# A change to a kernel

A Trainium2 kernel in Tile for eight cores. Each change is traced through the code before it is run; then its result is given, and at the end why.

## The inputs

From the reference program:

~~~python
D_MODEL = 1024
BATCH = 1
SEQ = 256
DEPTH = 1
GRID_W = 64
D_MIX = D_MODEL
HEAD_DIM = 64
N_Q_HEADS = 8
N_KV_HEADS = 2
GQA_GROUP = N_Q_HEADS // N_KV_HEADS
ATTN_W = N_Q_HEADS * HEAD_DIM
KV_W = N_KV_HEADS * HEAD_DIM
LRU_W = D_MIX - ATTN_W
LRU_BLOCKS = 8
LRU_BW = LRU_W // LRU_BLOCKS
LRU_C = 8.0
CONV_W = 4
CONV_PAD_L = 2
ROPE_THETA = 10000.0
ROPE_HALF = HEAD_DIM // 2
Q_BLOCK = 128
N_EXPERTS = 32
TOP_K = 4
D_FF = D_MODEL
SWIGLU_ALPHA = 1.702
SWIGLU_LIMIT = 7.0
MOE_BLOCK = 256
NORM_EPS = 1e-5
IN_W = ATTN_W + 2 * KV_W + 2 * LRU_W
kernel_name = 'hybrid_attn_rglru_moe_encoder'
_drawn_inputs = setup_float32
def setup_float32(seed: int = 0) -> dict:
    key = jax.random.key(0)
    ks = jax.random.split(key, 32)
    f32 = jnp.float32
    L = DEPTH
    def nrm(k, shape, fan_in):
        return jax.random.normal(k, shape, f32) * (fan_in ** -0.5)
    def gain(k, shape):
        return 1.0 + 0.05 * jax.random.normal(k, shape, f32)
    def bias(k, shape, s=0.01):
        return s * jax.random.normal(k, shape, f32)
    u = jax.random.uniform(ks[10], (L, 2, LRU_W), f32, minval=0.9, maxval=0.999)
    sgm = u ** (1.0 / LRU_C)
    lru_lam = jnp.log(sgm) - jnp.log1p(-sgm)
    return {
        'x': jax.random.normal(ks[0], (BATCH, SEQ, D_MODEL), f32),
        'norm1_g': gain(ks[1], (L, D_MODEL)),
        'w_in': nrm(ks[2], (L, D_MODEL, IN_W), D_MODEL),
        'q_norm_g': gain(ks[3], (L, HEAD_DIM)),
        'k_norm_g': gain(ks[4], (L, HEAD_DIM)),
        'conv_w': nrm(ks[5], (L, CONV_W, LRU_W), CONV_W),
        'conv_b': bias(ks[6], (L, LRU_W)),
        'lru_wa': nrm(ks[7], (L, 2, LRU_BLOCKS, LRU_BW, LRU_BW), LRU_BW),
        'lru_ba': bias(ks[8], (L, 2, LRU_W), 0.1),
        'lru_wi': nrm(ks[9], (L, 2, LRU_BLOCKS, LRU_BW, LRU_BW), LRU_BW),
        'lru_bi': bias(ks[11], (L, 2, LRU_W), 0.1),
        'lru_lam': lru_lam,
        'attn_out_g': gain(ks[12], (L, ATTN_W)),
        'lru_out_g': gain(ks[13], (L, LRU_W)),
        'w_out': nrm(ks[14], (L, D_MIX, D_MODEL), D_MIX),
        'norm2_g': gain(ks[15], (L, D_MODEL)),
        'w_router': nrm(ks[16], (L, D_MODEL, N_EXPERTS), D_MODEL),
        'b_router': bias(ks[17], (L, N_EXPERTS)),
        'w_gate': nrm(ks[18], (L, N_EXPERTS, D_MODEL, D_FF), D_MODEL),
        'b_gate': bias(ks[19], (L, N_EXPERTS, D_FF)),
        'w_up': nrm(ks[20], (L, N_EXPERTS, D_MODEL, D_FF), D_MODEL),
        'b_up': bias(ks[21], (L, N_EXPERTS, D_FF)),
        'w_down': nrm(ks[22], (L, N_EXPERTS, D_FF, D_MODEL), D_FF),
        'b_down': bias(ks[23], (L, N_EXPERTS, D_MODEL)),
        'final_g': gain(ks[24], (D_MODEL,)),
    }
def setup_float32(seed=0):
    import zlib
    import numpy as np
    out = dict(_drawn_inputs(seed))
    spreads = {}
    factors = {'b_gate': 8.0, 'b_up': 23.963, 'b_down': 8.0}
    for name, (base, spread) in spreads.items():
        noise = np.random.default_rng([zlib.crc32(name.encode()), seed]).standard_normal(out[name].shape)
        drawn = base * np.exp(spread * noise) if base else spread * noise
        out[name] = __import__('jax').numpy.asarray(drawn.astype(out[name].dtype))
    for name, factor in factors.items():
        out[name] = (out[name] * factor).astype(out[name].dtype)
    return out
def setup_inputs():
    return {k: jnp.asarray(v).astype(jnp.bfloat16) for k, v in setup_float32(0).items()}
~~~

## The kernel

This version passes the check below. Parts that the changes do not touch are left out, as marked.

~~~python
import math
import numpy as np
import ml_dtypes
import concourse.bass as bass
from concourse import mybir
BF = mybir.dt.bfloat16
FH = mybir.dt.float16
F32 = mybir.dt.float32
ALU = mybir.AluOpType
ACT = mybir.ActivationFunctionType
AX = mybir.AxisListType
GROUPS = [list(range(8))]
CAP = 128
RING = 50
OUTST = 4
def input_shard_spec():
    c = ("core_a", "core_b", "hbm")
    return {
        "conv_w": (None, None, c),
        "conv_b": (None, c),
        "lru_wa": (None, None, c, None, None),
        "lru_wi": (None, None, c, None, None),
# ... lines 23 to 36 left out
def _consts():
# ... lines 38 to 43 left out
    cs = np.concatenate([np.cos(ang), np.sin(ang)], 1).astype(np.float32)
    p = np.arange(128)
    rot = np.zeros((128, 128))
    for m in range(128):
        if m % 32 < 16:
            rot[m + 16, m] = -1.0
        else:
            rot[m - 16, m] = 1.0
    blk64 = (p[:, None] // 64 == p[None, :] // 64) * 1.0
    b4 = (p[:, None] % 64 // 2 == p[None, :] % 64 // 2) * 1.0
# ... lines 54 to 60 left out
    cb = np.concatenate([rot, blk64, sel2, utri, iota1, b4, ind], 1).astype(bf)
    return np.eye(128).astype(bf), cs, cb
def kernel(tc, ins, outs):
    nc = tc.nc
    out = outs[0]
    id_np, cs_np, cb_np = _consts()
    id_d = nc.inline_tensor(id_np, name="const_ident")
    cs_d = nc.inline_tensor(cs_np, name="const_rope")
    cb_d = nc.inline_tensor(cb_np, name="const_tab")
    pid = nc.partition_id()
    kvh = pid // 4
    V, S, G, T = nc.vector, nc.scalar, nc.gpsimd, nc.tensor
    EACT = mybir.EngineType.Activation
    def rsqrt(dst, src, scale, bias, post=0.0):
        S.activation(dst, src, ACT.Ln, scale=scale, bias=bias)
        S.activation(dst, dst, ACT.Exp, scale=-0.5, bias=post)
    with tc.sbuf_pool(name="const", bufs=1) as cp, tc.sbuf_pool(name="wring", bufs=RING) as wp, \
            tc.sbuf_pool(name="work", bufs=1) as sp:
        sync, act, pool = nc.sync, nc.scalar, nc.gpsimd
        eps = cp.tile([128, 4], F32, name="eps")
        V.memset(eps[:, 0:1], 1e-5)
        V.memset(eps[:, 1:2], 1e-30)
        V.memset(eps[0:64, 2:3], math.log(0.125))
        V.memset(eps[64:128, 2:3], 0.0)
        V.memset(eps[:, 3:4], 1e-6)
        mhalf = cp.tile([128, 1], F32, name="mhalf")
        V.memset(mhalf[:], -0.5)
        ones = cp.tile([128, 128], BF, name="ones")
        V.memset(ones[:], 1.0)
        xn = sp.tile([128, 2, 1024], BF, name="xn")
        win = sp.tile([128, 8, 384], BF, name="win")
        wsrc = ins["w_in"][0].rearrange("(k p) n -> p k n", p=128)
        def load_win(o, base, idx):
# ... lines 94 to 111 stand in the diff
        sel2 = cb[:, 256:258]
        utri, iota1, b4 = [cb[:, 258 + i * 128:386 + i * 128] for i in range(3)]
        ind5 = cb[:, 642:1154]
        Ra = sp.tile([8, 128], BF, name="Ra")
        Rb = sp.tile([3, 128], BF, name="Rb")
        g2r = sp.tile([8, 128], BF, name="g2r")
        pool.dma_start(out=Ra[0:4, 0:64], in_=ins["conv_w"][0])
# ... lines 119 to 128 stand in the diff
        wo = sp.tile([128, 8, 128], BF, name="wo")
        for h in range(2):
            sync.dma_start(out=wo[64 * (1 - h):64 * (1 - h) + 64, :, :],
                           in_=ins["w_out"][0, 512 * h:512 * h + 512, :].rearrange("(r p) n -> p r n", p=64))
        xs = sp.tile([128, 2, 128], BF, name="xs")
        sync.dma_start(out=xs[:], in_=ins["x"][0].rearrange("(p c) n -> p c n", c=2)[:, :, bass.ds(pid * 128, 128)])
        wrb = sp.tile([128, 32], BF, name="wrb")
        sync.dma_start(out=wrb[:], in_=ins["w_router"][0])
        brb = sp.tile([128, 32], BF, name="brb")
        sync.dma_start(out=brb[:], in_=ins["b_router"][0, :].partition_broadcast(128))
        sync.dma_start(out=g2r[:], in_=ins["norm2_g"][0, :].rearrange("(k p) -> k p", p=128))
        gfb = sp.tile([128, 256], BF, name="gfb")
        bgu = sp.tile([128, 4, 2, 2, 128], BF, name="bgu")
        V.memset(bgu[:], 0.0)
        V.memset(bgu[0:5, :, 1, :, :], 1.0)
        bdn = sp.tile([4, 1024], BF, name="bdn")
        wt = {}
        hist = []
        def load_small(dst, src):
            return lambda: sync.dma_start(out=dst, in_=src)
        fg = ins["final_g"]
        small = [load_small(bdn[:], ins["b_down"][0])]
        for i, kk in enumerate(("b_gate", "b_up")):
            for hf in range(2):
                small.append(load_small(bgu[0:4, :, i, hf, :], ins[kk][0].rearrange("e (h j f) -> h j e f", h=2, j=4)[hf]))
        for hf in range(2):
            small.append(load_small(gfb[hf * 64:hf * 64 + 64, :],
                                    bass.AP(fg.tensor if isinstance(fg, bass.AP) else fg, hf * 512,
                                            [[0, 32], [256, 2], [1, 256]])))
        def load_w(dst, src, outst=OUTST):
            d = sync.dma_start(out=dst, in_=src)
            if len(hist) >= outst:
                tc.add_manual_dep(d.ins, hist[-outst].ins.name,
                                  mybir.DependencyInfo(mybir.DependencyClass.Sync, mybir.DependencyReason.DATA))
            hist.append(d)
        order = [(0, "w_gate"), (0, "w_up")]
        for e in range(1, 4):
            order += [(e, "w_gate"), (e - 1, "w_down"), (e, "w_up")]
        order.append((3, "w_down"))
        for e, k in order:
            if True:
                for j in range(8):
                    w = wp.tile([128, 1024], BF, name="wt", tag="wt")
                    wt[e, k, j] = w
                    if e < 3 or k != "w_down":
                        load_w(w[:], ins[k][0, e, 128 * j:128 * j + 128, :])
                        if len(hist) > 4 and small:
                            small.pop(0)()
        for hf in range(2):
            for j in range(8):
                load_w(wt[3, "w_down", j][:, hf * 512:hf * 512 + 512],
                       ins["w_down"][0, 3, 128 * j:128 * j + 128, hf * 512:hf * 512 + 512], 7)
        ev1f = sp.tile([128, 8, 132], F32, name="ev1f")
        ev1 = ev1f[:].bitcast(FH)
        ev2f = sp.tile([128, 8, 194], F32, name="ev2f")
        ev2 = ev2f[:].bitcast(BF)
        ev3 = sp.tile([128, 8, 256], BF, name="ev3")
        ev4 = sp.tile([128, 8, 256], BF, name="ev4")
        def xchg(dst, src, kind, stream=None):
            with tc.collective(replica_groups=GROUPS, shared_outs=[dst], sems=1, stream=stream or dst.name) as cc:
# ... lines 189 to 299 stand in the diff
            V.tensor_mul(qr[:], t2[lo, :], fac[lo, :])
            V.tensor_mul(kr[:], t2[hi, :], fac[hi, :])
            gt = q.tile([64, 256], F32, name="gt")
            V.tensor_copy(gt[:], hG[:])
            gx = q.tile([64, 256], F32, name="gx")
# ... lines 305 to 397 stand in the diff
                tc.sbuf_pool(name="rt", bufs=1) as rt:
            B = {}
            for tag in ("gu00", "gu01", "gu10", "gu11", "m1", "m0", "y0", "y1"):
                B[tag] = pp.tile([128, 512], F32, name=tag, tag=tag)
                V.memset(B[tag][:], 0.0)
            def b4d(tag):
                return B[tag][:].rearrange("p (a b) -> p a b", a=4)
            def bbf(tag):
                return B[tag][:].bitcast(BF)
            lgs = rt.tile([128, 66], F32, name="lgs")
            V.tensor_reduce(lgs[:], ev2f[:, :, 128:194].rearrange("p r f -> p f r"), AX.X, ALU.add)
            r2 = rt.tile([128, 2], F32, name="r2")
            rsqrt(r2[:], lgs[:, 64:66], 1.0 / 1024, eps[:, 0:1])
            lg = rt.tile([128, 2, 32], F32, name="lg")
            m8 = rt.tile([128, 2, 8], F32, name="m8")
            nmx = rt.tile([128, 2], F32, name="nmx")
            ex = rt.tile([128, 2, 32], F32, name="ex")
            em = rt.tile([128, 2, 32], F32, name="em")
            sme = rt.tile([128, 2], F32, name="sme")
            gts = rt.tile([128, 2, 4], F32, name="gts")
            mk = rt.tile([128, 2, 4], BF, name="mk")
            for c in range(2):
                V.scalar_tensor_tensor(lg[:, c, :], lgs[:, 32 * c:32 * c + 32], r2[:, c:c + 1], brb[:], ALU.mult, ALU.add)
                V.max(m8[:, c, :], lg[:, c, :])
                V.tensor_scalar(mk[:, c, :], lg[:, c, bass.ds(pid * 4, 4)], m8[:, c, 3:4], None, ALU.is_ge)
            pos = B["m0"][:, 0:8].rearrange("p (c e) -> p c e", c=2)
            T.matmul(pos[:, 0, :], utri, mk[:, 0, :], start=True, stop=True)
            T.matmul(pos[:, 1, :], utri, mk[:, 1, :], start=True, stop=False)
            T.matmul(pos[:, 1, :], ones[:], mk[:, 0, :], start=False, stop=True)
            cntp = B["m1"][0:1, 0:4]
            for c in range(2):
                T.matmul(cntp, ones[:, 0:1], mk[:, c, :], start=(c == 0), stop=(c == 1))
            cnt = rt.tile([1, 4], mybir.dt.int32, name="cnt")
            V.tensor_scalar(cnt[:], cntp, 1.0, float(CAP), ALU.max, ALU.min)
            pm = rt.tile([128, 2, 4], F32, name="pm")
            V.scalar_tensor_tensor(pm[:], pos, 1.0, mk[:], ALU.add, ALU.mult)
            Pm = rt.tile([128, 4, 2, CAP], BF, name="Pm")
            for e in range(4):
                for c in range(2):
                    V.tensor_scalar(Pm[:, e, c, :], iota1, pm[:, c, e:e + 1], r2[:, c:c + 1], ALU.is_equal, ALU.mult)
            V.tensor_scalar_mul(nmx[:], m8[:, :, 0], -1.0)
            for c in range(2):
                S.activation(ex[:, c, :], lg[:, c, :], ACT.Exp, bias=nmx[:, c:c + 1])
                V.scalar_tensor_tensor(em[:, c, :], lg[:, c, :], m8[:, c, 3:4], ex[:, c, :], ALU.is_ge, ALU.mult,
                                       accum_out=sme[:, c:c + 1])
            V.reciprocal(sme[:], sme[:])
            gb = rt.tile([128, 2, 4], BF, name="gb")
            for c in range(2):
                V.tensor_scalar_mul(gts[:, c, :], em[:, c, bass.ds(pid * 4, 4)], sme[:, c:c + 1])
            V.tensor_copy(gb[:], gts[:])
            Pg = rt.tile([128, 4, 2, CAP], BF, name="Pg")
            for e in range(4):
                for c in range(2):
                    G.tensor_scalar(Pg[:, e, c, :], iota1, pm[:, c, e:e + 1], gts[:, c, e:e + 1], ALU.is_equal, ALU.mult)
            gT = rt.tile([4, 2, 128], BF, name="gT")
            PgT = rt.tile([128, 4, 2, 128], BF, name="PgT")
            send = [rt.tile([128, 2, 512], BF, name=f"send{h}") for h in range(2)]
            ident8 = rt.tile([128, 128], BF, name="ident8")
            G.tensor_scalar_mul(ident8[:], ident[:], 0.125)
# ... lines 457 to 463 stand in the diff
            yTs, xgs, gus, ggs, sgs, hs_, yss = {}, {}, {}, {}, {}, {}, {}
            def gather(e):
                xg = xgs[e] = rt.tile([128, 8, CAP], BF, name=f"xg{e}")
                for hb in range(2):
                    pg_ = b4d(f"m{hb}")
# ... lines 469 to 477 stand in the diff
                kn = ("w_gate", "w_up")[i]
                ps = [b4d(f"gu{i}{hf}") for hf in range(2)]
                for hf in range(2):
                    T.matmul(ps[hf].shape_from_register(reg2[e]), bgu[:, e, i, hf, :],
                             ind5.rearrange("p (a b) -> p a b", a=4).shape_from_register(reg2[e]),
                             start=True, stop=False, skip_group_check=True)
                for k in range(8):
                    for hf in range(2):
                        for fc in range(4):
                            f = hf * 4 + fc
                            T.matmul(ps[hf][:, fc, :].shape_from_register(reg1[e]), wt[e, kn, k][:, f * 128:(f + 1) * 128],
                                     xgs[e][:, k, :].shape_from_register(reg1[e]),
                                     start=False, stop=(k == 7), skip_group_check=True)
                gus[e, i] = ps
                for hf in range(2):
                    if i == 0:
                        gg = ggs[e, hf] = q.tile([128, 4, CAP], BF, name=f"gg{hf}")
                        V.tensor_scalar_min(gg[:], ps[hf], 7.0)
                        sg = sgs[e, hf] = q.tile([128, 4, CAP], BF, name=f"sg{hf}")
                        S.activation(sg[:], gg[:], ACT.Sigmoid, scale=1.702)
                        V.tensor_mul(sg[:], sg[:], gg[:])
                    else:
                        if hf == 0:
                            hs_[e] = q.tile([128, 8, CAP], BF, name="h")
                        uu = ggs[e, hf]
                        V.tensor_scalar(uu[:], ps[hf], 8.0, -6.0, ALU.min, ALU.max)
                        V.tensor_mul(hs_[e][:, hf * 4:hf * 4 + 4, :], uu[:], sgs[e, hf][:])
            def down_a(e):
                yT = yTs[e] = q.tile([128, 8, CAP], BF, name="yT")
                ps = [b4d(f"y{hf}") for hf in range(2)]
                for hf in range(2):
                    for dc in range(4):
                        d = (hf * 4 + dc) * 128
                        for k in range(8):
                            T.matmul(ps[hf][:, dc, :].shape_from_register(reg1[e]), wt[e, "w_down", k][:, d:d + 128],
                                     hs_[e][:, k, :].shape_from_register(reg1[e]), start=(k == 0), stop=(k == 7),
                                     skip_group_check=True)
                S.copy(yT[:, 0:4, :], ps[0])
                V.tensor_copy(yT[:, 4:8, :], ps[1])
            def down_b(e):
                ys = yss[e] = rt.tile([128, 1024], BF, name=f"ys{e}")
                yt = bbf("y0")
                for dc in range(8):
                    T.transpose(yt[:, dc * 128:dc * 128 + 128], yTs[e][:, dc, :], ident[:])
                S.copy(ys[:, 0:512], yt[:, 0:512])
                V.tensor_copy(ys[:, 512:1024], yt[:, 512:1024])
            def gates_t():
                for c in range(2):
                    gtp = bbf("m1")[0:4, 0:128]
                    T.transpose(gtp, gb[:, c, :], ident[:])
                    S.copy(gT[:, c, :], gtp)
                for e in range(4):
                    pt_ = bbf(f"m{e % 2}")[:, 0:256].rearrange("p (c t) -> p c t", c=2)
                    for c in range(2):
                        T.transpose(pt_[:, c, :], Pg[:, e, c, :], ident[:])
                    S.copy(PgT[:, e, :, :], pt_)
# ... lines 534 to 537 left out
            def comb(hf, part):
                b = hf * 512
                for c in range(2):
                    if part == 0:
                        tag = f"m{c}" if hf == 0 else f"gu0{c}"
                        cm = cms[hf, c] = B[tag]
                        T.matmul(cm[:], ident8[:], ev2[:, 4 * hf:4 * hf + 4, c * 128:(c + 1) * 128], start=True, stop=False)
                        T.matmul(cm[:], gT[:, c, :], bdn[:, b:b + 512], start=False, stop=False)
                    for e in ((0, 1), (2,))[part]:
                        T.matmul(cms[hf, c][:], PgT[:, e, c, :], yss[e][:, b:b + 512], start=False, stop=False)
            def last(hf):
                b = hf * 512
                S.copy(ys[:, b:b + 256], y[hf][:, 0:256])
                V.tensor_copy(ys[:, b + 256:b + 512], y[hf][:, 256:512])
                for c in range(2):
                    T.matmul(cms[hf, c][:], PgT[:, 3, c, :], ys[:, b:b + 512], start=False, stop=True)
                S.copy(send[hf][:, 0, :], cms[hf, 0][:])
                V.tensor_copy(send[hf][:, 1, :], cms[hf, 1][:])
            def a2a(hf):
                hh = slice(hf * 64, hf * 64 + 64)
                xchg(ev3[hh], send[hf][:].rearrange("p c (q f) -> p (c q) f", q=2),
                     dict(rearrange="R (S a) b c -> S (a b) R c", sizes=dict(a=16)), stream=f"a2a{hf}")
            def reduce(hf):
                hh = slice(hf * 64, hf * 64 + 64)
                for r in range(8):
                    T.matmul(x3p[hh, :], ident[hh, hh], ev3[hh, r, :], start=(r == 0), stop=(r == 7))
                S.activation(jk[hh, :], x3p[hh, :], ACT.Square, accum_out=ss3[hh, :])
            def down3(hf):
                y[hf] = B[f"y{1 - hf}"]
                for k in range(8):
# ... lines 568 to 582 stand in the diff
            proj(2, 1)
            down_b(1)
            comb(0, 0)
            proj(3, 0)
            down_a(2)
            comb(1, 0)
            proj(3, 1)
            down_b(2)
            comb(0, 1)
            comb(1, 1)
            down3(0)
            last(0)
            a2a(0)
            down3(1)
            last(1)
            a2a(1)
            x3p = B["gu10"][:, 0:256]
            reduce(0)
            reduce(1)
            b4f = rt.tile([128, 128], F32, name="b4f")
            G.tensor_copy(b4f[:], b4)
            s3p = B["gu11"][:, 0:1]
            T.matmul(s3p, b4f[:], ss3[:], start=True, stop=True)
            man2.__exit__(None, None, None)
            r3 = rt.tile([128, 1], F32, name="r3")
            V.tensor_scalar(r3[:], s3p, 1.0 / 1024, 1e-5, ALU.mult, ALU.add)
            G.tensor_tensor(r3[:], r3[:], mhalf[:], ALU.pow)
            pay4 = rt.tile([128, 256], BF, name="pay4")
            V.scalar_tensor_tensor(pay4[:], x3p, r3[:], gfb[:], ALU.mult, ALU.mult)
            xchg(ev4[:], pay4[:], dict(repeat="R p f -> S p R f"))
# ... lines 613 to 616 left out
~~~

## The check

Each version is built for the chip and then run in the instruction-level simulator with its race detector on. The run must end, and the outputs must be finite and agree with the reference within bounds. A version can fail by a data race, a semaphore race, a deadlock, NaN or inf, wrong values, a read of memory that it has not written, or a refusal by the build. The simulator fills memory that was never written with NaN and refuses most reads of bytes that still belong to an earlier tile. Tile gives a tile its slot at its first write; tiles of one tag take their slots in the order in which the code first writes them, while other ready work may be reordered; a deadlock over slots is found when the kernel is built.

## Change 1, to the kernel above

~~~diff
--- before.py
+++ after.py
@@ -94,18 +94,15 @@
             sync.dma_start(out=win[:, :, o:o + 64], in_=wsrc[:, :, bass.ds(idx * 64 + base, 64)])
         for c in range(2):
             sync.dma_start(out=xn[:, c, :], in_=ins["x"][0, c * 128:(c + 1) * 128, :])
-        load_win(128, 768, pid)
         load_win(0, 0, pid)
         load_win(64, 512, kvh)
+        load_win(128, 768, pid)
         load_win(256, 1280, pid)
         load_win(320, 640, kvh)
         g1r = sp.tile([8, 128], BF, name="g1r")
         act.dma_start(out=g1r[:], in_=ins["norm1_g"][0, :].rearrange("(k p) -> k p", p=128))
         ident = cp.tile([128, 128], BF, name="ident")
         act.dma_start(out=ident[:], in_=id_d[:, :])
-        lw = sp.tile([64, 2, 2, 64], BF, name="lw")
-        act.dma_start(out=lw[:, 0, :, :], in_=ins["lru_wa"][0, :, 0].rearrange("d i j -> i d j"))
-        act.dma_start(out=lw[:, 1, :, :], in_=ins["lru_wi"][0, :, 0].rearrange("d i j -> i d j"))
         cb = cp.tile([128, cb_np.shape[1]], BF, name="cb")
         act.dma_start(out=cb[:], in_=cb_d[:, :])
         rot, blk64 = cb[:, 0:128], cb[:, 128:256]
@@ -119,10 +116,13 @@
         pool.dma_start(out=Ra[4:5, 0:64], in_=ins["conv_b"][0:1, :])
         for row, k in ((5, "lru_lam"), (6, "lru_ba"), (7, "lru_bi")):
             pool.dma_start(out=Ra[row:row + 1, :], in_=ins[k][0].flatten().unsqueeze(0))
+        pool.dma_start(out=Rb[0:1, 0:64], in_=ins["q_norm_g"][0:1, :])
+        pool.dma_start(out=Rb[0:1, 64:128], in_=ins["k_norm_g"][0:1, :])
+        lw = sp.tile([64, 2, 2, 64], BF, name="lw")
+        pool.dma_start(out=lw[:, 0, :, :], in_=ins["lru_wa"][0, :, 0].rearrange("d i j -> i d j"))
+        pool.dma_start(out=lw[:, 1, :, :], in_=ins["lru_wi"][0, :, 0].rearrange("d i j -> i d j"))
         cs = sp.tile([128, 2, 256], F32, name="cs")
         pool.dma_start(out=cs[0:64, :, :], in_=cs_d[:, :].rearrange("p (a t) -> p a t", a=2))
-        pool.dma_start(out=Rb[0:1, 0:64], in_=ins["q_norm_g"][0:1, :])
-        pool.dma_start(out=Rb[0:1, 64:128], in_=ins["k_norm_g"][0:1, :])
         pool.dma_start(out=Rb[1:2, 0:64], in_=ins["lru_out_g"][0:1, :])
         pool.dma_start(out=Rb[1:2, 64:128], in_=ins["attn_out_g"][0:1, :])
         pool.dma_start(out=Rb[2:3, :], in_=ins["norm2_g"][0:1, bass.ds(pid * 128, 128)])
@@ -189,111 +189,101 @@
                 (r,) = cc.sems
                 inc = cc.remote_dma_broadcast_einops(dst, src, remote_sem=r, **kind)
                 cc.wait_inc(r, inc, acquire=[dst])
-        identf = cp.tile([128, 128], F32, name="identf")
-        V.tensor_copy(identf[:], ident[:])
-        ident16 = cp.tile([128, 128], FH, name="ident16")
-        V.tensor_copy(ident16[:], ident[:])
         hi, lo = slice(64, 128), slice(0, 64)
+        ET = mybir.EngineType
         with tc.psum_pool(name="ps1", bufs=1) as pp, tc.sbuf_pool(name="p1", bufs=1) as q:
+            man = tc.manual_schedule(engines={ET.PE, ET.Activation, ET.DVE, ET.Pool})
+            man.__enter__()
+            S.preload_act_table_set("natural_log_exp_and_others")
             up = q.tile([128, 260], FH, name="up")
             V.memset(up[:], 0.0)
-            man = tc.manual_schedule(engines={EACT})
-            man.__enter__()
-            S.preload_act_table_set("natural_log_exp_and_others")
-            V.tensor_copy(Ra[0:5, 64:128], Ra[0:5, 0:64])
             junk = q.tile([128, 1024], BF, name="junk")
+            junk2 = q.tile([128, 1024], BF, name="junk2")
             ss1 = q.tile([128, 2], F32, name="ss1")
             r1n = q.tile([128, 2], F32, name="r1n")
             xs16 = q.tile([128, 2, 1024], FH, name="xs16")
+            ident16 = cp.tile([128, 128], FH, name="ident16")
+            identf = cp.tile([128, 128], F32, name="identf")
             S.activation(junk[:], xn[:, 0, :], ACT.Square, accum_out=ss1[:, 0:1])
-            junk2 = q.tile([128, 1024], BF, name="junk2")
+            rsqrt(r1n[:, 0:1], ss1[:, 0:1], 1.0 / 1024, eps[:, 0:1])
+            V.tensor_copy(ident16[:], ident[:])
             V.scalar_tensor_tensor(junk2[:], xn[:, 1, :], 1.0, xn[:, 1, :], ALU.mult, ALU.mult, accum_out=ss1[:, 1:2])
-            for c in range(2):
-                rsqrt(r1n[:, c:c + 1], ss1[:, c:c + 1], 1.0 / 1024, eps[:, 0:1])
-                V.tensor_scalar_mul(xs16[:, c, :], xn[:, c, :], r1n[:, c:c + 1])
+            rsqrt(r1n[:, 1:2], ss1[:, 1:2], 1.0 / 1024, eps[:, 0:1])
+            V.tensor_scalar_mul(xs16[:, 0, :], xn[:, 0, :], r1n[:, 0:1])
             prm = pp.tile([128, 32], F32, name="prm", tag="b7")
             T.matmul(prm[:, 0:8], g1r[:], ident[0:8, 0:8], start=True, stop=True)
             g1 = q.tile([128, 8], F32, name="g1")
             V.tensor_copy(g1[:], prm[:, 0:8])
+            V.tensor_scalar_mul(xs16[:, 1, :], xn[:, 1, :], r1n[:, 1:2])
+            xT = q.tile([128, 8, 256], FH, name="xT")
+            tps = [pp.tile([128, 4, 256], FH, name=f"tp{hb}", tag=f"b{hb}") for hb in range(2)]
+            for c in range(2):
+                for k in range(8):
+                    T.transpose(tps[k % 2][:, k // 2, c * 128:(c + 1) * 128], xs16[:, c, k * 128:(k + 1) * 128], ident16[:])
+            for k in range(8):
+                if k % 2:
+                    S.activation(xT[:, k, :], tps[1][:, k // 2, :], ACT.Copy, scale=g1[:, k:k + 1])
+                else:
+                    V.tensor_scalar_mul(xT[:, k, :], tps[0][:, k // 2, :], g1[:, k:k + 1])
+            V.tensor_copy(Ra[0:5, 64:128], Ra[0:5, 0:64])
+            G.tensor_copy(win[:, :, 192:256], win[:, :, 128:192])
+            hX = pp.tile([128, 256], F32, name="hX", tag="b3")
+            hA = pp.tile([128, 256], F32, name="hA", tag="b4")
+            hG = pp.tile([64, 256], F32, name="hG", tag="b5")
+            hV = pp.tile([128, 2, 64], F32, name="hV", tag="b6")
             T.matmul(prm[:, 8:16], Ra[:], ident[0:8, 0:8], start=True, stop=True)
+            for k in range(8):
+                T.matmul(hA[:], win[:, k, 0:128], xT[:, k, :], start=(k == 0), stop=(k == 7))
+            T.matmul(prm[:, 16:17], Rb[0:1, :], ident[0:1, 0:1], start=True, stop=True)
+            for k in range(8):
+                T.matmul(hX[:], win[:, k, 128:256], xT[:, k, :], start=(k == 0), stop=(k == 7))
             pa = q.tile([128, 8], F32, name="pa")
             V.tensor_copy(pa[:], prm[:, 8:16])
-            xT = q.tile([128, 8, 256], FH, name="xT")
-            tps = [pp.tile([128, 4, 256], FH, name=f"tp{hb}", tag=f"b{hb}") for hb in range(2)]
-            for c in range(2):
-                for k in range(8):
-                    T.transpose(tps[k // 4][:, k % 4, c * 128:(c + 1) * 128], xs16[:, c, k * 128:(k + 1) * 128], ident16[:])
-            G.tensor_copy(win[:, :, 192:256], win[:, :, 128:192])
+            dgw = q.tile([128, 4, 128], BF, name="dgw")
+            G.tensor_tensor(dgw[:], ident[:].unsqueeze(1).broadcast_to([128, 4, 128]),
+                            pa[:, 0:4].unsqueeze(2).broadcast_to([128, 4, 128]), ALU.mult)
             sa = q.tile([128, 2], F32, name="sa")
-            dgw = q.tile([128, 4, 128], BF, name="dgw")
             S.activation(sa[:, 0:1], pa[:, 5:6], ACT.Abs)
             S.activation(sa[:, 0:1], sa[:, 0:1], ACT.Exp, scale=-1.0)
             S.activation(sa[:, 0:1], sa[:, 0:1], ACT.Ln, bias=1.0)
-            for k in range(8):
-                if k % 2:
-                    S.activation(xT[:, k, :], tps[k // 4][:, k % 4, :], ACT.Copy, scale=g1[:, k:k + 1])
-                else:
-                    V.tensor_scalar_mul(xT[:, k, :], tps[k // 4][:, k % 4, :], g1[:, k:k + 1])
-            G.tensor_tensor(dgw[:], ident[:].unsqueeze(1).broadcast_to([128, 4, 128]),
-                            pa[:, 0:4].unsqueeze(2).broadcast_to([128, 4, 128]), ALU.mult)
+            pq = q.tile([128, 1], F32, name="pq")
+            V.tensor_copy(pq[:], prm[:, 16:17])
+            qg = q.tile([128, 256], FH, name="qg")
+            V.tensor_scalar_mul(qg[:], hA[:], pq[:])
+            sqk = q.tile([128, 256], BF, name="sqk")
+            S.activation(sqk[:], hA[:], ACT.Square)
+            nrm = pp.tile([128, 256], F32, name="nrm", tag="b7")
+            T.matmul(nrm[:], blk64, sqk[:], start=True, stop=True)
+            rq = pp.tile([128, 256], F32, name="rq", tag="b2")
+            T.matmul(rq[:], rot, qg[:], start=True, stop=True)
+            fac = q.tile([128, 256], F32, name="fac")
+            rsqrt(fac[:], nrm[:], 1.0 / 64, eps[:, 3:4], eps[:, 2:3])
+            G.tensor_copy(cs[hi, 0, :], cs[lo, 0, :])
+            t1 = q.tile([128, 256], F32, name="t1")
+            G.tensor_mul(t1[:], qg[:], cs[:, 0, :])
+            G.tensor_copy(cs[hi, 1, :], cs[lo, 1, :])
             spl = q.tile([128, 4], F32, name="spl")
+            bah = q.tile([128, 2], F32, name="bah")
+            G.tensor_scalar_mul(bah[:], pa[:, 6:8], 0.5)
             G.tensor_scalar(sa[:, 1:2], pa[:, 5:6], -1.0, 0.0, ALU.mult, ALU.max)
             G.tensor_add(spl[:, 0:1], sa[:, 0:1], sa[:, 1:2])
             G.tensor_scalar_mul(spl[:, 1:2], spl[:, 0:1], -4.0)
             G.tensor_scalar_mul(spl[:, 2:3], spl[:, 0:1], 4.0)
-            bah = q.tile([128, 2], F32, name="bah")
-            G.tensor_scalar_mul(bah[:], pa[:, 6:8], 0.5)
-            T.matmul(prm[:, 16:19], Rb[:], ident[0:3, 0:3], start=True, stop=True)
-            pb = q.tile([128, 3], F32, name="pb")
-            V.tensor_copy(pb[:], prm[:, 16:19])
-            G.tensor_copy(cs[hi, :, :], cs[lo, :, :])
-            hX = pp.tile([128, 256], F32, name="hX", tag="b3")
-            hA = pp.tile([128, 256], F32, name="hA", tag="b4")
-            hG = pp.tile([64, 256], F32, name="hG", tag="b5")
-            hV = pp.tile([128, 2, 64], F32, name="hV", tag="b6")
-            for k in range(8):
-                T.matmul(hX[:], win[:, k, 128:256], xT[:, k, :], start=(k == 0), stop=(k == 7))
-            for k in range(8):
-                T.matmul(hA[:], win[:, k, 0:128], xT[:, k, :], start=(k == 0), stop=(k == 7))
+            S.preload_act_table_set("exp_and_others")
             V.tensor_copy(up[:, 2:258], hX[:])
-            qg = q.tile([128, 256], FH, name="qg")
-            V.tensor_scalar_mul(qg[:], hA[:], pb[:, 0:1])
-            sqk = q.tile([128, 256], BF, name="sqk")
-            S.activation(sqk[:], hA[:], ACT.Square)
             xcp = pp.tile([128, 256], F32, name="xcp", tag="b0")
             for j in range(4):
                 T.matmul(xcp[:], dgw[:, j, :], up[:, j:j + 256], start=(j == 0), stop=(j == 3))
-            nrm = pp.tile([128, 256], F32, name="nrm", tag="b7")
-            T.matmul(nrm[:], blk64, sqk[:], start=True, stop=True)
+            for k in range(8):
+                T.matmul(hG[:], win[:, k, 256:320], xT[:, k, :], start=(k == 0), stop=(k == 7))
             xcb = q.tile([64, 256], FH, name="xcb")
-            S.activation(xcb[:], xcp[lo, :], ACT.Identity, bias=pa[lo, 4:5])
-            rq = pp.tile([128, 256], F32, name="rq", tag="b2")
-            T.matmul(rq[:], rot, qg[:], start=True, stop=True)
+            V.tensor_scalar_add(xcb[:], xcp[lo, :], pa[lo, 4:5])
             rp = pp.tile([128, 256], F32, name="rp", tag="b1")
             ip = pp.tile([128, 256], F32, name="ip", tag="b3")
             T.matmul(rp[:], lw[:, 0, :, :].rearrange("p a b -> p (a b)"), xcb[:], start=True, stop=True)
             T.matmul(ip[:], lw[:, 1, :, :].rearrange("p a b -> p (a b)"), xcb[:], start=True, stop=True)
-            fac = q.tile([128, 256], F32, name="fac")
-            rsqrt(fac[:], nrm[:], 1.0 / 64, eps[:, 3:4], eps[:, 2:3])
-            S.preload_act_table_set("exp_and_others")
-            for k in range(8):
-                T.matmul(hG[:], win[:, k, 256:320], xT[:, k, :], start=(k == 0), stop=(k == 7))
-            for c in range(2):
-                for k in range(8):
-                    T.matmul(hV[:, c, :], xT[:, k, c * 128:(c + 1) * 128], win[:, k, 320:384],
-                             start=(k == 0), stop=(k == 7))
-            t1 = q.tile([128, 256], F32, name="t1")
-            G.tensor_mul(t1[:], qg[:], cs[:, 0, :])
             t2 = q.tile([128, 256], F32, name="t2")
             V.tensor_mul(t2[:], rq[:], cs[:, 1, :])
-            xc = q.tile([128, 256], F32, name="xc")
-            V.tensor_scalar_add(xc[:], xcp[:], pa[:, 4:5])
-            thr_ = q.tile([128, 256], F32, name="thr_")
-            S.activation(thr_[:], rp[:], ACT.Tanh, scale=0.5, bias=bah[:, 0:1])
-            tz = q.tile([128, 256], F32, name="tz")
-            S.activation(tz[:], thr_[:], ACT.Tanh, scale=spl[:, 2:3], bias=spl[:, 2:3])
-            thi = q.tile([128, 256], F32, name="thi")
-            S.activation(thi[:], ip[:], ACT.Tanh, scale=0.5, bias=bah[:, 1:2])
             V.tensor_add(t2[:], t2[:], t1[:])
             qr = q.tile([64, 256], FH, name="qr")
             kr = q.tile([64, 256], FH, name="kr")
@@ -305,93 +295,134 @@
             G.tensor_mul(gx[:], gt[:], gt[:])
             G.tensor_scalar(gx[:], gx[:], 0.044715, 1.0, ALU.mult, ALU.add)
             G.tensor_mul(gx[:], gx[:], gt[:])
-            S.activation(gx[:], gx[:], ACT.Tanh, scale=0.7978845608028654)
-            vs = q.tile([128, 2, 64], FH, name="vs")
-            S.copy(vs[:], hV[:])
-            S.preload_act_table_set("natural_log_exp_and_others")
+            thr_ = q.tile([128, 256], F32, name="thr_")
+            S.activation(thr_[:], rp[:], ACT.Tanh, scale=0.5, bias=bah[:, 0:1])
+            tz = q.tile([128, 256], F32, name="tz")
+            S.activation(tz[:], thr_[:], ACT.Tanh, scale=spl[:, 2:3], bias=spl[:, 2:3])
+            thi = q.tile([128, 256], F32, name="thi")
+            S.activation(thi[:], ip[:], ACT.Tanh, scale=0.5, bias=bah[:, 1:2])
+            sm = q.tile([128, 2], F32, name="sm")
+            pes, scs = [], []
+            nm = q.tile([128, 2], F32, name="nm")
+            for c in range(2):
+                sc = pp.tile([128, 256], F32, name=f"sc{c}", tag=("b4", "b7")[c])
+                scs.append(sc)
+                T.matmul(sc[:], qr[:, c * 128:(c + 1) * 128], kr[:], start=True, stop=True)
+                V.tensor_reduce(nm[:, c:c + 1], sc[:], AX.X, ALU.max, negate=True)
+            for c in range(2):
+                for k in range(8):
+                    T.matmul(hV[:, c, :], xT[:, k, c * 128:(c + 1) * 128], win[:, k, 320:384],
+                             start=(k == 0), stop=(k == 7))
+            xc = q.tile([128, 256], F32, name="xc")
+            V.tensor_scalar_add(xc[:], xcp[:], pa[:, 4:5])
             den = q.tile([128, 256], F32, name="den")
             V.scalar_tensor_tensor(den[:], tz[:], 1.0, tz[:], ALU.add, ALU.mult)
             av = q.tile([128, 256], F32, name="av")
+            S.activation(gx[:], gx[:], ACT.Tanh, scale=0.7978845608028654)
+            S.preload_act_table_set("natural_log_exp_and_others")
             S.activation(den[:], den[:], ACT.Ln, bias=eps[:, 1:2])
             S.activation(den[:], den[:], ACT.Exp, scale=-0.5)
             S.activation(av[:], thr_[:], ACT.Exp, scale=spl[:, 1:2], bias=spl[:, 1:2])
+            for c in range(2):
+                pe = q.tile([128, 256], FH, name=f"pe{c}")
+                pes.append(pe)
+                S.activation(pe[:], scs[c][:], ACT.Exp, bias=nm[:, c:c + 1], accum_out=sm[:, c:c + 1])
             xi = q.tile([128, 256], F32, name="xi")
             V.scalar_tensor_tensor(xi[:], thi[:], 1.0, xc[:], ALU.add, ALU.mult)
             V.scalar_tensor_tensor(xi[:], xi[:], 0.7071067811865476, tz[:], ALU.mult, ALU.mult)
-            pT = pp.tile([128, 2, 256], FH, name="pT", tag="b5")
-            pTs = q.tile([128, 2, 256], FH, name="pTs")
-            sm = q.tile([128, 2], F32, name="sm")
-            pes, scs = [], []
-            nm = q.tile([128, 2], F32, name="nm")
-            for c in range(2):
-                sc = pp.tile([128, 256], F32, name=f"sc{c}", tag=("b4", "b7")[c])
-                T.matmul(sc[:], qr[:, c * 128:(c + 1) * 128], kr[:], start=True, stop=True)
-                V.tensor_reduce(nm[:, c:c + 1], sc[:], AX.X, ALU.max, negate=True)
-                pe = q.tile([128, 256], FH, name=f"pe{c}")
-                pes.append(pe)
-                S.activation(pe[:], sc[:], ACT.Exp, bias=nm[:, c:c + 1], accum_out=sm[:, c:c + 1])
+            vs = q.tile([128, 2, 64], FH, name="vs")
+            V.tensor_copy(vs[:], hV[:])
+            V.scalar_tensor_tensor(gx[:], gx[:], 1.0, gt[:], ALU.add, ALU.mult)
             V.tensor_mul(xi[:], xi[:], den[:])
             hs = q.tile([128, 256], F32, name="hs")
             V.tensor_tensor_scan(hs[lo, :], av[lo, :], xi[lo, :], 0.0, ALU.mult, ALU.add)
-            V.tensor_tensor_scan(hs[hi, ::-1], av[hi, ::-1], xi[hi, ::-1], 0.0, ALU.mult, ALU.add)
             V.reciprocal(sm[:], sm[:])
+            pT = pp.tile([128, 2, 256], FH, name="pT", tag="b5")
+            pTs = q.tile([128, 2, 256], FH, name="pTs")
             for c in range(2):
                 V.tensor_scalar_mul(pes[c][:], pes[c][:], sm[:, c:c + 1])
                 for s2 in range(2):
                     T.transpose(pT[:, s2, c * 128:(c + 1) * 128], pes[c][:, s2 * 128:(s2 + 1) * 128], ident16[:])
-            V.tensor_copy(pTs[:, 0, :], pT[:, 0, :])
-            S.copy(pTs[:, 1, :], pT[:, 1, :])
+            V.tensor_tensor_scan(hs[hi, ::-1], av[hi, ::-1], xi[hi, ::-1], 0.0, ALU.mult, ALU.add)
+            S.copy(pTs[:], pT[:])
             at = pp.tile([64, 256], F32, name="at", tag="b0")
             for s2 in range(2):
                 T.matmul(at[:], vs[:, s2, :], pTs[:, s2, :], start=(s2 == 0), stop=(s2 == 1))
+            T.matmul(prm[:, 17:19], Rb[0:3, :], ident[0:3, 1:3], start=True, stop=True)
+            pb = q.tile([128, 2], F32, name="pb")
+            S.copy(pb[:], prm[:, 17:19])
             pay1f = q.tile([128, 132], F32, name="pay1f")
             pay1 = pay1f[:].bitcast(FH)
             sq = q.tile([128, 256], BF, name="sq")
-            S.activation(sq[hi, :], at[:], ACT.Square)
-            V.tensor_scalar_mul(pay1[hi, 0:256], at[:], pb[hi, 1:2])
-            V.scalar_tensor_tensor(gx[:], gx[:], 1.0, gt[:], ALU.add, ALU.mult)
             hsum = q.tile([64, 256], F32, name="hsum")
             V.tensor_add(hsum[:], hs[hi, :], hs[lo, :])
             lru = q.tile([64, 256], F32, name="lru")
             V.scalar_tensor_tensor(lru[:], hsum[:], 0.5, gx[:], ALU.mult, ALU.mult)
+            V.tensor_scalar_mul(pay1[lo, 0:256], lru[:], pb[lo, 0:1])
+            S.activation(sq[hi, :], at[:], ACT.Square)
             S.activation(sq[lo, :], lru[:], ACT.Square)
-            V.tensor_scalar_mul(pay1[lo, 0:256], lru[:], pb[lo, 1:2])
+            V.tensor_scalar_mul(pay1[hi, 0:256], at[:], pb[hi, 0:1])
             ssp = pp.tile([128, 4], F32, name="ssp", tag="b2")
             for c in range(2):
                 T.matmul(ssp[:, 2 * c:2 * c + 2], sq[:, c::2], sel2, start=True, stop=True)
             V.tensor_copy(pay1f[:, 128:132], ssp[:])
             xchg(ev1f[:], pay1f[:], dict(repeat="R p f -> S p R f"))
-            wr = q.tile([128, 32], F32, name="wr")
-            G.tensor_scalar_mul(wr[:], wrb[:], pb[:, 2:3])
-            g2p = pp.tile([128, 8], F32, name="g2p", tag="b1")
+            wr16 = q.tile([128, 32], FH, name="wr16")
+            V.tensor_scalar_mul(wr16[:], wrb[:], pb[:, 1:2])
+            xsp = pp.tile([128, 2, 128], BF, name="xsp", tag="b6")
+            for c in range(2):
+                T.transpose(xsp[:, c, :], xs[:, c, :], ident[:])
+            xsT = q.tile([128, 2, 128], BF, name="xsT")
+            V.tensor_copy(xsT[:], xsp[:])
+            wop = pp.tile([128, 8, 128], BF, name="wop", tag="b1")
+            for r in range(8):
+                T.transpose(wop[:, r, :], wo[:, r, :], ident[:])
+            woT = q.tile([128, 8, 128], BF, name="woT")
+            S.copy(woT[:, 0:4, :], wop[:, 0:4, :])
+            V.tensor_copy(woT[:, 4:8, :], wop[:, 4:8, :])
+            xlp = pp.tile([128, 2, 32], F32, name="xlp", tag="b5")
+            for c in range(2):
+                T.matmul(xlp[:, c, :], xsT[:, c, :], wr16[:], start=True, stop=True)
+            wrp = pp.tile([128, 8, 32], F32, name="wrp", tag="b0")
+            for r in range(8):
+                T.matmul(wrp[:, r, :], woT[:, r, :], wr16[:], start=True, stop=True)
+            xlg = q.tile([128, 2, 32], F32, name="xlg")
+            V.tensor_copy(xlg[:], xlp[:])
+            wor = q.tile([128, 8, 32], FH, name="wor")
+            V.tensor_copy(wor[:], wrp[:])
+            g2p = pp.tile([128, 8], F32, name="g2p", tag="b2")
             T.matmul(g2p[:], g2r[:], ident[0:8, 0:8], start=True, stop=True)
             g2 = sp.tile([128, 8], F32, name="g2")
-            V.tensor_copy(g2[:], g2p[:])
+            S.copy(g2[:], g2p[:])
+            V.tensor_copy(identf[:], ident[:])
             ssr = q.tile([128, 4], F32, name="ssr")
             V.tensor_reduce(ssr[:], ev1f[:, :, 128:132].rearrange("p r f -> p f r"), AX.X, ALU.add)
             ral = q.tile([128, 4], F32, name="ral")
             rsqrt(ral[:], ssr[:], 1.0 / 512, eps[:, 0:1])
             psL = pp.tile([128, 2, 128], F32, name="psL", tag="b3")
             psA = pp.tile([128, 2, 128], F32, name="psA", tag="b4")
+            lgL = pp.tile([128, 2, 32], F32, name="lgL", tag="b6")
+            lgA = pp.tile([128, 2, 32], F32, name="lgA", tag="b7")
             for c in range(2):
                 for r in range(8):
                     T.matmul(psL[:, c, :], ev1[lo, r, c:256:2], wo[lo, r, :], start=(r == 0), stop=(r == 7))
                     T.matmul(psA[:, c, :], ev1[hi, r, c:256:2], wo[hi, r, :], start=(r == 0), stop=(r == 7))
+            for c in range(2):
+                for r in range(8):
+                    T.matmul(lgL[:, c, :], ev1[lo, r, c:256:2], wor[lo, r, :], start=(r == 0), stop=(r == 7))
+                    T.matmul(lgA[:, c, :], ev1[hi, r, c:256:2], wor[hi, r, :], start=(r == 0), stop=(r == 7))
             x2 = q.tile([128, 2, 128], F32, name="x2")
             pay2f = q.tile([128, 194], F32, name="pay2f")
             pay2 = pay2f[:].bitcast(BF)
-            x2p = pp.tile([128, 2, 128], F32, name="x2p", tag="b5")
-            x2T = q.tile([128, 2, 128], F32, name="x2T")
-            lgp = pp.tile([128, 2, 32], F32, name="lgp", tag="b6")
             for c in range(2):
                 V.scalar_tensor_tensor(x2[:, c, :], psL[:, c, :], ral[:, 2 * c:2 * c + 1], xs[:, c, :], ALU.mult, ALU.add)
-                V.scalar_tensor_tensor(x2[:, c, :], psA[:, c, :], ral[:, 2 * c + 1:2 * c + 2], x2[:, c, :], ALU.mult, ALU.add)
-                S.activation(junk[:, 0:128], x2[:, c, :], ACT.Square, accum_out=pay2f[:, 192 + c:193 + c])
-                G.tensor_copy(pay2[:, c * 128:(c + 1) * 128], x2[:, c, :])
-                T.transpose(x2p[:, c, :], x2[:, c, :], identf[:])
-                V.tensor_copy(x2T[:, c, :], x2p[:, c, :])
-                T.matmul(lgp[:, c, :], x2T[:, c, :], wr[:], start=True, stop=True)
-            V.tensor_copy(pay2f[:, 128:192], lgp[:].rearrange("p c n -> p (c n)"))
+                V.scalar_tensor_tensor(pay2[:, c * 128:(c + 1) * 128], psA[:, c, :], ral[:, 2 * c + 1:2 * c + 2],
+                                       x2[:, c, :], ALU.mult, ALU.add)
+                S.activation(junk[:, 0:128], pay2[:, c * 128:(c + 1) * 128], ACT.Square, accum_out=pay2f[:, 192 + c:193 + c])
+            for c in range(2):
+                V.scalar_tensor_tensor(xlg[:, c, :], lgL[:, c, :], ral[:, 2 * c:2 * c + 1], xlg[:, c, :], ALU.mult, ALU.add)
+                V.scalar_tensor_tensor(pay2f[:, 128 + 32 * c:160 + 32 * c], lgA[:, c, :], ral[:, 2 * c + 1:2 * c + 2],
+                                       xlg[:, c, :], ALU.mult, ALU.add)
             xchg(ev2f[:], pay2f[:], dict(repeat="R p f -> S p R f"))
             man.__exit__(None, None, None)
         with tc.psum_pool(name="ps2", bufs=1) as pp, tc.sbuf_pool(name="moe", bufs=2) as q, \
@@ -457,7 +488,7 @@
             man2 = tc.manual_schedule(engines={mybir.EngineType.PE})
             man2.__enter__()
             reg1, reg2 = {}, {}
-            for e in range(4):
+            def load_count(e):
                 n = T.value_load(cnt[0:1, e:e + 1], min_val=1, max_val=CAP)
                 reg1[e], reg2[e] = T.shape_register(2 * e), T.shape_register(2 * e + 1)
                 T.move_shape([reg1[e], reg2[e]], [[(1, n)], [(1, n), (CAP, 4)]])
@@ -469,9 +500,13 @@
                     for kk in range(4):
                         k = hb * 4 + kk
                         for c in range(2):
-                            T.matmul(pg_[:, kk, :].shape_from_register(reg1[e]), ev2[:, k, c * 128:(c + 1) * 128],
-                                     Pm[:, e, c, :].shape_from_register(reg1[e]),
-                                     start=(c == 0), stop=(c == 1))
+                            if e == 0:
+                                T.matmul(pg_[:, kk, :], ev2[:, k, c * 128:(c + 1) * 128], Pm[:, e, c, :],
+                                         start=(c == 0), stop=(c == 1))
+                            else:
+                                T.matmul(pg_[:, kk, :].shape_from_register(reg1[e]), ev2[:, k, c * 128:(c + 1) * 128],
+                                         Pm[:, e, c, :].shape_from_register(reg1[e]),
+                                         start=(c == 0), stop=(c == 1))
                     V.tensor_tensor(xg[:, 4 * hb:4 * hb + 4, :], pg_,
                                     g2[:, 4 * hb:4 * hb + 4].unsqueeze(2).broadcast_to([128, 4, CAP]), ALU.mult)
             def proj(e, i):
@@ -568,15 +603,19 @@
                     T.matmul(y[hf][:], hs_[3][:, k, :], wt[3, "w_down", k][:, hf * 512:hf * 512 + 512],
                              start=(k == 0), stop=(k == 7))
             gather(0)
+            load_count(0)
+            proj(0, 0)
+            load_count(1)
             gather(1)
-            proj(0, 0)
             proj(0, 1)
+            load_count(2)
             gather(2)
             proj(1, 0)
             down_a(0)
             gates_t()
             proj(1, 1)
             down_b(0)
+            load_count(3)
             gather(3)
             proj(2, 0)
             down_a(1)
~~~

### Trace

1. The diff, in order.
 - Loads: the `load_win` calls are reordered, the `lw` loads move from the act queue to pool, and the `Rb[0:1]` loads come earlier.
 - Phase 1: `manual_schedule` grows from `{EACT}` to PE, Activation, DVE and Pool. `ident16` and `identf` move inside it.
 - `tps` is indexed `k % 2`, `k // 2` (banks b0, b1).
 - `prm` (tag b7) is filled by four matmuls: 0:8, 8:16, 16:17, and much later 17:19. `pb` splits into `pq` and a two-column `pb`.
 - Attention, scan and gelu lines are reordered on tags b0 to b7.
 - The router product is rebuilt with `wr16`, `xsp`, `wop`, `xlp`, `wrp`, `lgL` and `lgA`. The transposes of `x2` go.
 - MoE: the register loop becomes `load_count(e)`, and `gather(0)` uses full shapes.

2. Loads. `lw` has one `sp` tile, written by two pool DMAs before the `rp` and `ip` matmuls read it. `Rb[0:1, 0:64]` and `Rb[0:1, 64:128]` both precede the 16:17 matmul in the code, and rows 1 and 2 precede the 17:19 matmul. Tile tracks each of these as a RAW dependency, and every byte has a writer. `win` columns 192:256 are copied from 128:192 on Pool after the DMA and before `hX`. Closed.

3. `tps` layout. For k=0 the transpose writes `tps[0][:, 0, ...]`, and the read for k=0 is `tps[0][:, k // 2, :]`. For k=5 both use `tps[1][:, 2, ...]`, and for k=7 both use `tps[1][:, 3, ...]`. The size is 4*256*2 = 2048 bytes, one bank. Writer and reader agree on every trip.

4. Tag sequences, in order of first write by the code:
 - b0: `tps[0]`, `xcp`, `at`, `wrp`.
 - b1: `tps[1]`, `rp`, `wop`.
 - b2: `rq`, `ssp`, `g2p`.
 - b3: `hX`, `ip`, `psL`.
 - b4: `hA`, `sc0`, `psA`.
 - b5: `hG`, `pT`, `xlp`.
 - b6: `hV`, `xsp`, `lgL`.
 - b7: `prm`, `nrm`, `sc1`, `lgA`.
 The pool has `bufs=1`, so each tag has one slot. A later tile's first write must wait for the earlier tile's release, and the release depends on all accessors of that tile.

5. b0. Does `xcp` keep a late reader past `at`? `xcp` is read by `xcb` and by `V.tensor_scalar_add(xc[:], xcp[:], pa[:, 4:5])`. The latter stands before the `xi` lines in DVE order, and nothing ahead of it on DVE needs `at`. `at` comes after `pTs`. This tag closes.

6. b3, b4, b5, b6. `hX` is last read by `V.tensor_copy(up[:, 2:258], hX[:])`, ahead of the `ip` matmul. `hA` is read by `qg` and `sqk` before `sc0`. `hG` is read by `gt` before `pT`. `hV` is read by `vs` before `xsp`. In each case the last reader stands before the successor's first write, and no edge points backward.

7. b7. The lines, in code order:
 - `prm = pp.tile([128, 32], F32, name="prm", tag="b7")`, first written by `T.matmul(prm[:, 0:8], ...)`.
 - `T.matmul(prm[:, 16:17], Rb[0:1, :], ...)`, read by `V.tensor_copy(pq[:], prm[:, 16:17])`.
 - `nrm = pp.tile([128, 256], F32, name="nrm", tag="b7")`, first written by `T.matmul(nrm[:], blk64, sqk[:], ...)`.
 - `sc1`, also tag b7, first written by the `qr`/`kr` matmul for c=1.
 - After `at`: `T.matmul(prm[:, 17:19], Rb[0:3, :], ident[0:3, 1:3], start=True, stop=True)`, then `S.copy(pb[:], prm[:, 17:19])`.
 Is the last pair still an access to the first b7 tile? No new `prm` is made anywhere between; the name is bound once, so both lines touch the original tile.

8. Hand run of b7. Slot 0 goes to `prm`. Its accessors are the matmuls on 0:8, 8:16, 16:17 and 17:19 and the copies `g1`, `pa`, `pq` and `pb`. The release therefore needs the `pb` copy. `nrm` needs slot 0, so the `nrm` matmul needs the `pb` copy, which in turn needs the 17:19 matmul.

9. Could the scheduler pull the 17:19 matmul and `pb` forward? Their inputs `Rb` and `ident` are ready early. However, the region is now `engines={ET.PE, ET.Activation, ET.DVE, ET.Pool}`, which keeps the written order on these engines. On PE the `nrm` matmul stands before the 17:19 matmul. On ACT, `rsqrt(fac[:], nrm[:], ...)` stands before `S.copy(pb[:], ...)`. Two cycles result:
 - PE: `nrm` matmul waits for the release of `prm`, which waits for `pb`, which waits for the 17:19 matmul, which is queued behind the `nrm` matmul.
 - ACT: `pb` is queued behind the `fac` Ln, which waits for `nrm`, which waits for the release of `prm`, which waits for `pb`.
 ACT was already in the manual set before the change, so the second cycle does not depend on PE joining it.

10. Was the earlier order free of it? The removed lines wrote `prm[:, 16:19]` and copied all three columns to `pb` on DVE before `nrm` was written. The removed `V.tensor_copy(pb[:], prm[:, 16:19])` ended `prm`'s life early; the new split carries it past `nrm` and `sc1`.

11. Could it instead appear as a stale read of `prm` after `nrm` and `sc1` took the bank? That needs the slot handed over while an accessor remains, and the release depends on all accessors. So the block comes at allocation, not at a read.

12. Router rebuild, briefly. `wop` is 8*128*2 = 2048 bytes, one bank. `xsp` and `wop` are bf16 transposes with even runs. Per the Trainium skill's PSUM page, such pairs land at their own addresses. `woT`, `wor`, `xlg` and `xsT` are written before they are read. The `lgL` and `lgA` row halves sit in b6 and b7, different banks. Pool's new operands are in SBUF. All are legal.

13. MoE. `load_count(0)` precedes `proj(0, 0)`, `load_count(1)` precedes `gather(1)`, and the counts for 2 and 3 precede their gathers. `gather(0)` writes all 128 columns and `reg1[0]` is first used in `proj(0, 0)`. Every register index exists before use.

14. Weighing. The one fault found is the b7 slot cycle of steps 8 and 9. It needs no timing and holds on every schedule that keeps the written order of either PE or ACT. A cycle over slots is found while the kernel is built, so it precedes any simulated value. The forecast is a deadlock over the `b7` slot, reported between `nrm` and the late `prm[:, 17:19]`.

Verdict before the run: it deadlocks (chance of passing: 4 in 100).

### Result

The version deadlocked.

~~~text
concourse.bass_interp.DeadlockException: Deadlock detected!
Tile nrm_475 (needed by I-476, InstMatmult from kernel.py::256) is waiting for a slot of tag 'b7' of pool 'ps1' (bufs=1); all of that tag's slots are held by prm_405.
Tile wt_275 (needed by I-276, InstDMACopy from kernel.py::159) is waiting for a slot of tag 'wt' (without tag= or offset=, a tile's tag is its name) of pool 'wring' (bufs=50); all of that tag's slots are held by wt_168, wt_170, wt_172, wt_174, wt_176, wt_179, wt_182, wt_185, wt_188, wt_191, wt_194, wt_197, wt_199, wt_201, wt_203, wt_205, wt_207, wt_209, wt_211, wt_213, wt_215, wt_217, wt_219, wt_221, wt_223, wt_225, wt_227, wt_229, wt_231, wt_233, wt_235, wt_237, wt_239, wt_241, wt_243, wt_245, wt_247, wt_249, wt_251, wt_253, wt_255, wt_257, wt_259, wt_261, wt_263, wt_265, wt_267, wt_269, wt_2 [cut]
If the tiles on a line above must be live at the same time, raise bufs= for their tag or give some of them another tag.
Core 0, ins I-278, InstDMACopy from kernel.py::159 deadlocked waiting for instruction I-276, InstDMACopy from kernel.py::159 to start in instruction I-278
Core 0, ins I-280, InstDMACopy from kernel.py::159 deadlocked waiting for instruction I-278, InstDMACopy from kernel.py::159 to start in instruction I-280
Core 0, ins I-290, InstDMACopy from kernel.py::159 deadlocked waiting for instruction I-282, InstDMACopy from kernels/t
~~~

## Trying a fix

Steps 7 to 9 found this fault: `nrm_475` wants the one `b7` slot, held by `prm_405` until `pb` is copied. The cut `wt_275` line has all 50 ring slots waiting behind it. A repair can end `prm` at `pq` and give columns 17:19 their own later `b7` tile.

~~~diff
--- before.py
+++ after.py
@@ -349,7 +349,8 @@
             for s2 in range(2):
                 T.matmul(at[:], vs[:, s2, :], pTs[:, s2, :], start=(s2 == 0), stop=(s2 == 1))
-            T.matmul(prm[:, 17:19], Rb[0:3, :], ident[0:3, 1:3], start=True, stop=True)
+            prb = pp.tile([128, 2], F32, name="prb", tag="b7")
+            T.matmul(prb[:], Rb[0:3, :], ident[0:3, 1:3], start=True, stop=True)
             pb = q.tile([128, 2], F32, name="pb")
-            S.copy(pb[:], prm[:, 17:19])
+            S.copy(pb[:], prb[:])
             pay1f = q.tile([128, 132], F32, name="pay1f")
             pay1 = pay1f[:].bitcast(FH)
~~~

Tag `b7` now runs `prm`, `nrm`, `sc1`, `prb`, `lgA`. `pq` frees `prm` before `nrm`; the second Exp of `pes` frees `sc1` ahead of `prb`; `pb` frees `prb` ahead of `lgA`. No bank is added. What the deadlock could hide is a second order cycle, of which the printed lines show none, or router logits that the new fp16 `wr16` and `wor` push over a top-4 boundary. Those leave a modest risk. Chance of passing: 85 in 100.

The patched version passed the check.

The run confirms that the slot cycle is gone and that no second fault shows in the check; the patched version was not run on a chip. The patch cures the fault for the check and keeps the late load of rows 1 and 2. `prb` now waits for `sc1` to be released. By the printed order, tag `b2`, between `rq` and `ssp`, would also do; that was not run. The first paragraph of this section says the cut `wt_275` line "has all 50 ring slots waiting behind it"; in fact `wt_275` waits for a slot, and all are held.

## Why change 1 failed

The deciding rule is the language's slot rule: a tag with one slot passes it on only after all accessors of the tile that holds it, and an ordered engine cannot run a later accessor ahead of the next tile's use. The message shows the held slot, and the code gives the order. Before the change, the copy of all three columns stood ahead of the next tile's first write and ended `prm` in time.

On a chip. The build stops while the instructions are being ordered, so no program exists and nothing reaches a chip.

The trace in hindsight. The forecast was right, and steps 7 to 9 decided it; they hold. The message prints the first link of step 8's chain; the rest is read from the code.

Step 9 rested on manual scheduling keeping the written order of its engines. The deadlock agrees with that, though the message, as far as it is printed, does not name the engine that closes the cycle. The patched version keeps the other rewrites, and its pass agrees with what steps 2, 3, 5, 6, 12 and 13 found legal, as far as the check goes.

To carry over. When a read or write of a tile whose tag has one slot is moved later inside a manually ordered region, list the tiles of that tag in order of first write and check that no accessor of the earlier tile waits, through engine order or data, for an instruction that needs the next one.
